# A change to a kernel

A Trainium2 kernel in Tile. Each change is traced through the code before it is run; then its result is given, and at the end why.

## The inputs

From the reference program:

~~~python
D_MODEL = 2048
BATCH = 1
SEQ = 512
DEPTH = 1
CHUNK = 64
PLE_DIM = 256
D_MIX = D_MODEL
RET_WIDTH = D_MIX // 2
DIFF_WIDTH = D_MIX - RET_WIDTH
RET_HEADS = 8
RET_DV = RET_WIDTH // RET_HEADS
RET_DK = RET_DV // 2
DIFF_HEADS = 8
DIFF_DV = DIFF_WIDTH // DIFF_HEADS
DIFF_DH = DIFF_DV // 2
Q_BLOCK = 128
ROPE_BASE = 10000.0
EPS = 1e-6
RET_Q_COLS = RET_HEADS * RET_DK
RET_K_COLS = RET_HEADS * RET_DK
RET_V_COLS = RET_WIDTH
RET_G_COLS = RET_WIDTH
DIFF_Q_COLS = DIFF_HEADS * 2 * DIFF_DH
DIFF_K_COLS = DIFF_HEADS * 2 * DIFF_DH
DIFF_V_COLS = DIFF_WIDTH
DIFF_G_COLS = DIFF_WIDTH
D_IN = RET_Q_COLS + RET_K_COLS + RET_V_COLS + RET_G_COLS + DIFF_Q_COLS + DIFF_K_COLS + DIFF_V_COLS + DIFF_G_COLS
kernel_name = 'hybrid_retention_diffattn_layer'
F32 = jnp.float32
_first_inputs = setup_inputs
_narrow_inputs = setup_inputs
~~~

The reference program's inputs, by name, type and shape:

~~~text
x: float32 [1, 512, 2048]
p: float32 [1, 1, 512, 256]
attn_norm: float32 [1, 2048]
w_in: float32 [1, 2048, 7168]
ret_gn: float32 [1, 1024]
diff_qn: float32 [1, 64]
diff_kn: float32 [1, 64]
diff_lq1: float32 [1, 64]
diff_lk1: float32 [1, 64]
diff_lq2: float32 [1, 64]
diff_lk2: float32 [1, 64]
diff_subln: float32 [1, 128]
w_out: float32 [1, 2048, 2048]
ple_norm: float32 [1, 2048]
w_ple_gate: float32 [1, 2048, 2048]
w_ple_proj: float32 [1, 256, 2048]
~~~

## The kernel

This version passes the check below.

~~~python
from collections import deque
from contextlib import ExitStack
import numpy as np
import concourse.bass as bass
import concourse.tile as tile
from concourse import mybir
from concourse.masks import make_identity
from concourse._compat import with_exitstack
F32 = mybir.dt.float32
F32R = mybir.dt.float32r
AF = mybir.ActivationFunctionType
ALU = mybir.AluOpType
AX = mybir.AxisListType
P = 128
S = 512
D = 2048
KB = D // P
EPS = 1e-6
CW = 256
OFF_RQ, OFF_RK, OFF_RV, OFF_RG = 0, 512, 1024, 2048
OFF_DQ, OFF_DK, OFF_DV, OFF_DG = 3072, 4096, 5120, 6144
NEG = -1.0e30
def f(ap):
    return ap.bitcast(F32)
@with_exitstack
def tile_layer(
    ctx: ExitStack,
    tc: tile.TileContext,
    xT: bass.AP,
    pT: bass.AP,
    w_in: bass.AP,
    w_out: bass.AP,
    w_gate: bass.AP,
    w_proj: bass.AP,
    cols: bass.AP,
    lams: bass.AP,
    cosT: bass.AP,
    sinT: bass.AP,
    decay: bass.AP,
    outT: bass.AP,
):
    nc = tc.nc
    PSUM = bass.MemoryType.PSUM
    const = ctx.enter_context(tc.tile_pool(name="const", bufs=1))
    upool = ctx.enter_context(tc.tile_pool(name="upool", bufs=1))
    wpool = ctx.enter_context(tc.tile_pool(name="wpool", bufs=4))
    onp = ctx.enter_context(tc.tile_pool(name="onp", bufs=1))
    tmp = ctx.enter_context(tc.tile_pool(name="tmp", bufs=2))
    small = ctx.enter_context(tc.tile_pool(name="small", bufs=4))
    ps = ctx.enter_context(tc.tile_pool(name="ps", bufs=1, space=PSUM))
    def bank(tag, bufs, name):
        return ps.tile([P, S], F32, tag=tag, name=name, bufs=bufs)
    nc.scalar.preload_act_table_set("natural_log_exp_and_others")
    ident = const.tile([P, P], F32, name="ident")
    make_identity(nc, ident)
    ones = const.tile([P, P], F32R, name="ones")
    nc.vector.memset(f(ones), 1.0)
    bd = const.tile([P, P], F32R, name="bd")
    nc.vector.memset(f(bd), 0.0)
    nc.vector.memset(f(bd)[0:64, 0:64], 1.0)
    nc.vector.memset(f(bd)[64:128, 64:128], 1.0)
    ct = const.tile([P, 43], F32, name="ct")
    nc.scalar.dma_start(ct, cols)
    g_attn, g_ple, g_ret = ct[:, 0:16], ct[:, 16:32], ct[:, 32:40]
    g_dk = ct[:, 41:42]
    lt = const.tile([P, 4, 64], F32, name="lt")
    nc.scalar.dma_start(lt, lams)
    g_dq = const.tile([P, 1], F32, name="g_dq")
    nc.vector.tensor_scalar(g_dq, ct[:, 40:41], 0.125, None, ALU.mult)
    g_sub = const.tile([P, 1], F32, name="g_sub")
    nc.vector.tensor_scalar(g_sub, ct[:, 42:43], 0.8, None, ALU.mult)
    lsum = const.tile([P, 2], F32, name="lsum")
    lpr = const.tile([P, 2, 64], F32, name="lpr")
    nc.vector.tensor_tensor(lpr[:, 0, :], lt[:, 0, :], lt[:, 1, :], ALU.mult)
    nc.vector.tensor_tensor(lpr[:, 1, :], lt[:, 2, :], lt[:, 3, :], ALU.mult)
    nc.vector.tensor_reduce(lsum, lpr, AX.X, ALU.add)
    lexp = const.tile([P, 2], F32, name="lexp")
    nc.scalar.activation(lexp, lsum, AF.Exp)
    lam = const.tile([P, 1], F32, name="lam")
    nc.vector.tensor_tensor(lam, lexp[:, 0:1], lexp[:, 1:2], ALU.subtract)
    nc.vector.tensor_scalar(lam, lam, 0.2, None, ALU.add)
    coef = const.tile([P, 2], F32, name="coef")
    labs = const.tile([P, 1], F32, name="labs")
    nc.vector.scalar_tensor_tensor(labs, lam, -1.0, lam, ALU.mult, ALU.max)
    nc.vector.tensor_scalar(labs, labs, 1.0, None, ALU.max)
    nc.vector.reciprocal(coef[:, 0:1], labs)
    nc.vector.scalar_tensor_tensor(coef[:, 1:2], lam, -1.0, coef[:, 0:1], ALU.mult, ALU.mult)
    eps_d = const.tile([P, 1], F32, name="eps_d")
    nc.vector.tensor_scalar(eps_d, coef[:, 0:1], coef[:, 0:1], EPS, ALU.mult, ALU.mult)
    nc.vector.tensor_scalar(eps_d, eps_d, 2.0**-62, None, ALU.max)
    thr = const.tile([P, 1], F32, name="thr")
    nc.vector.tensor_scalar(thr, coef[:, 0:1], 0.5, 2.0**64, ALU.min, ALU.mult)
    nc.vector.tensor_scalar(thr, thr, thr, None, ALU.mult)
    def split(hi, lo, src, gain=None):
        if gain is None:
            nc.scalar.activation(hi, src, AF.Copy)
            nc.vector.tensor_tensor(lo, src, f(hi), ALU.subtract)
        else:
            nc.scalar.activation(hi, src, AF.Copy, scale=gain)
            nc.vector.scalar_tensor_tensor(lo, src, gain, f(hi), ALU.mult, ALU.subtract)
    def mm3(out, ah, al, bh, bl, start, stop):
        nc.tensor.matmul(out, lhsT=ah, rhs=bh, start=start, stop=False, skip_group_check=True)
        nc.tensor.matmul(out, lhsT=ah, rhs=bl, start=False, stop=False, skip_group_check=True)
        nc.tensor.matmul(out, lhsT=al, rhs=bh, start=False, stop=stop, skip_group_check=True)
    def wchunk(wd, n0, nk, name, first=False):
        wv = wd.rearrange("(kb p) n -> p kb n", p=P)
        for k0 in range(0, nk, 4):
            kn = min(4, nk - k0)
            with tc.high_priority():
                raw = wpool.tile([P, 4, CW], F32, tag="wraw", name=f"wr_{name}_{k0}", bufs=2)
                step = 2 if first and k0 == 0 else kn
                for s in range(0, kn, step):
                    nc.sync.dma_start(raw[:, s:s + step, :], wv[:, k0 + s:k0 + s + step, n0:n0 + CW])
            for s in range(0, kn, 2):
                with tc.high_priority():
                    wh = wpool.tile([P, 2, CW], F32R, tag="whi", name=f"wh_{name}_{k0 + s}")
                    wl = wpool.tile([P, 2, CW], F32R, tag="wlo", name=f"wl_{name}_{k0 + s}")
                    split(wh, wl, raw[:, s:s + 2, :])
                yield k0 + s, wh, wl
    steps = deque()
    def run(job):
        for _ in job:
            if steps:
                step = steps.popleft()
                if step is not None:
                    step()
    def flush():
        while steps:
            step = steps.popleft()
            if step is not None:
                step()
    def proj_fm(wd, n0, nk, mh, ml, name, done, tag=("acc", 4), first=False):
        acc = [bank(*tag, f"acc_{name}_{j}") for j in range(2)]
        for k0, wh, wl in wchunk(wd, n0, nk, name, first):
            for s in range(2):
                k = k0 + s
                for j in range(2):
                    c = slice(j * P, (j + 1) * P)
                    mm3(acc[j], wh[:, s, c], wl[:, s, c], mh[k], ml[k], k == 0, k == nk - 1)
            if k0 + 2 < nk:
                yield
        done(acc)
        yield
    u_hi, u_lo = [], []
    rcol = const.tile([P, 4], F32, name="rcol")
    R1 = const.tile([P, S], F32, name="R1")
    def proj_v(n0, pool, name, done, first=False):
        acc = [bank("acc", 4, f"acc_{name}_{j}") for j in range(2)]
        for k0, wh, wl in wchunk(w_in, n0, KB, name, first):
            for s in range(2):
                k = k0 + s
                for t in range(4):
                    c = slice(t * P, (t + 1) * P)
                    o = acc[t // 2][:, (t % 2) * CW:(t % 2 + 1) * CW]
                    mm3(o, u_hi[k][:, c], u_lo[k][:, c], wh[:, s, :], wl[:, s, :],
                        k == 0 and t % 2 == 0, k == KB - 1)
            if k0 + 2 < KB:
                yield
        vh = pool.tile([P, 4, CW], F32R, tag="vh", name=f"vh_{name}")
        vl = pool.tile([P, 4, CW], F32R, tag="vl", name=f"vl_{name}")
        for t in range(4):
            o = acc[t // 2][:, (t % 2) * CW:(t % 2 + 1) * CW]
            split(vh[:, t, :], vl[:, t, :], o, rcol[:, t:t + 1])
        done(vh, vl)
        yield
    def rsqrt(y, z, ss, scale):
        nc.scalar.activation(y, ss, AF.Ln, scale=scale)
        nc.scalar.activation(y, y, AF.Exp, scale=-0.5)
        nc.scalar.activation(z, y, AF.Square)
        nc.vector.scalar_tensor_tensor(z, ss, -0.5 * scale, z, ALU.mult, ALU.mult)
    with ExitStack() as st:
        xp = st.enter_context(tc.tile_pool(name="xp", bufs=1))
        ssum = xp.tile([P, S], F32, name="ssum")
        for k in range(KB):
            xt = xp.tile([P, S], F32, tag=f"xt{k}", name=f"xt{k}")
            nc.scalar.dma_start(xt, xT[k * P:(k + 1) * P, :])
            uh = upool.tile([P, S], F32R, tag=f"uh{k}", name=f"uh{k}")
            ul = upool.tile([P, S], F32R, tag=f"ul{k}", name=f"ul{k}")
            split(uh, ul, xt, g_attn[:, k:k + 1])
            u_hi.append(uh)
            u_lo.append(ul)
            sq = ssum if k == 0 else tmp.tile([P, S], F32, tag="sq", name=f"xsq{k}")
            nc.scalar.activation(sq, xt, AF.Square)
            if k:
                nc.vector.tensor_tensor(ssum, ssum, sq, ALU.add)
        sh = tmp.tile([P, S], F32R, tag="hi", name="s1h", bufs=1)
        sl = tmp.tile([P, S], F32R, tag="lo", name="s1l", bufs=1)
        split(sh, sl, ssum)
    def row_norm():
        def rms_inv(out, src, a, y, z):
            nc.vector.tensor_scalar(a, src, 1.0 / D, EPS, ALU.mult, ALU.add)
            rsqrt(y, z, a, 1.0)
            nc.vector.scalar_tensor_tensor(out, z, 1.5, y, ALU.add, ALU.mult)
        pc = bank("tp", 1, "rc_ps")
        for t in range(4):
            c = slice(t * P, (t + 1) * P)
            nc.tensor.matmul(pc[:, 2 * t:2 * t + 2], lhsT=sh[:, c], rhs=ones[:, 0:2],
                             start=True, stop=False, skip_group_check=True)
            nc.tensor.matmul(pc[:, 2 * t:2 * t + 2], lhsT=sl[:, c], rhs=ones[:, 0:2],
                             start=False, stop=True, skip_group_check=True)
        pr = bank("o", 1, "r1_ps")
        nc.tensor.matmul(pr, lhsT=ones, rhs=sh, start=True, stop=False)
        nc.tensor.matmul(pr, lhsT=ones, rhs=sl, start=False, stop=True)
        rms_inv(rcol, pc[:, 0:8].rearrange("p (t two) -> p t two", two=2)[:, :, 0],
                *(small.tile([P, 4], F32, tag="sts", name=f"rc{i}") for i in range(3)))
        rms_inv(R1, pr, tmp.tile([P, S], F32, tag="t0", name="r1a"),
                tmp.tile([P, S], F32, tag="y", name="r1y", bufs=1),
                tmp.tile([P, S], F32, tag="sq", name="r1z"))
    def squares(src, eps, name, pool=tmp, bufs=1):
        sq = pool.tile([P, S], F32, tag="sq", name=f"sq_{name}", bufs=2)
        nc.scalar.activation(sq, src, AF.Square)
        sh = pool.tile([P, S], F32R, tag="hi", name=f"sqh_{name}", bufs=bufs)
        sl = pool.tile([P, S], F32R, tag="lo", name=f"sql_{name}", bufs=bufs)
        nc.vector.tensor_scalar(sh, sq, eps, None, ALU.add)
        nc.vector.scalar_tensor_tensor(sl, sq, eps, f(sh), ALU.add, ALU.subtract)
        return sq, sh, sl
    def normed(t, sq, sel, width, tag, name, cut=None):
        z, sh, sl = sq
        ss = bank(tag, 1, f"ss_{name}")
        nc.tensor.matmul(ss, lhsT=sel, rhs=sh, start=True, stop=False)
        nc.tensor.matmul(ss, lhsT=sel, rhs=sl, start=False, stop=True)
        y = tmp.tile([P, S], F32, tag="y", name=f"y_{name}", bufs=1)
        rsqrt(y, z, ss, 1.0 / width)
        if cut is not None:
            nc.vector.scalar_tensor_tensor(y, ss, cut, y, ALU.is_lt, ALU.mult)
        nc.vector.tensor_tensor(t, t, y, ALU.mult)
        nc.vector.scalar_tensor_tensor(t, z, 1.5, t, ALU.add, ALU.mult)
    on_d = [onp.tile([P, S], F32, tag=f"ond{h}", name=f"ond{h}") for h in range(8)]
    A0, A1 = slice(0, 64), slice(64, 128)
    with ExitStack() as st:
        dp = st.enter_context(tc.tile_pool(name="dp", bufs=2))
        def stack_q(t, h):
            qa = dp.tile([P, S], F32R, tag="qa", name=f"qa{h}")
            qb = dp.tile([P, S], F32R, tag="qb", name=f"qb{h}")
            nc.scalar.activation(qa[A0], t[A0], AF.Copy, scale=g_dq[A0])
            nc.scalar.activation(qb[A1], t[A1], AF.Copy, scale=g_dq[A1])
            nc.vector.scalar_tensor_tensor(qa[A1], t[A0], g_dq[A0], f(qa)[A0], ALU.mult, ALU.subtract)
            nc.vector.scalar_tensor_tensor(qb[A0], t[A1], g_dq[A1], f(qb)[A1], ALU.mult, ALU.subtract)
            return qa, qb
        def stack_k(t, h):
            k0 = dp.tile([P, S], F32R, tag="k0", name=f"k0{h}")
            k1 = dp.tile([P, S], F32R, tag="k1", name=f"k1{h}")
            kl = dp.tile([P, S], F32R, tag="kl", name=f"kl{h}")
            nc.scalar.activation(k0[A0], t[A0], AF.Copy, scale=g_dk[A0])
            nc.scalar.activation(k1[A1], t[A1], AF.Copy, scale=g_dk[A1])
            nc.vector.tensor_copy(k0[A1], f(k0)[A0])
            nc.vector.tensor_copy(k1[A0], f(k1)[A1])
            nc.vector.scalar_tensor_tensor(kl[A0], t[A0], g_dk[A0], f(k0)[A0], ALU.mult, ALU.subtract)
            nc.vector.scalar_tensor_tensor(kl[A1], t[A1], g_dk[A1], f(k1)[A1], ALU.mult, ALU.subtract)
            return k0, k1, kl
        def diff_steps(h, pair):
            own = {}
            j = h % 2
            def scores(b):
                qa, qb = pair["q", j]
                k0, k1, kl = pair["k", j]
                L = (b + 1) * P
                c = slice(b * P, (b + 1) * P)
                sts = small.tile([P, 4], F32, tag="sts", name=f"sts{h}_{b}")
                pt = [dp.tile([P, S], F32, tag=f"p{i}", name=f"p{i}_{h}_{b}") for i in range(2)]
                for i, (qs, ks, half) in enumerate(((qa, k0, A0), (qb, k1, A1))):
                    sc = bank("sc", 2, f"sc{h}_{b}_{i}")
                    nc.tensor.matmul(sc[:, :L], lhsT=qs[:, c], rhs=ks[:, :L], start=True, stop=False)
                    nc.tensor.matmul(sc[:, :L], lhsT=qs[half, c], rhs=kl[half, :L], start=False, stop=True)
                    nc.vector.memset(sc[A0, L - 64:L], NEG)
                    nc.vector.tensor_reduce(sts[:, i:i + 1], sc[:, :L], AX.X, ALU.max, negate=True)
                    nc.scalar.activation(pt[i][:, :L], sc[:, :L], AF.Exp, bias=sts[:, i:i + 1],
                                         accum_out=sts[:, 2 + i:3 + i])
                rs = small.tile([P, 2], F32, tag="rs", name=f"rs{h}_{b}")
                nc.vector.reciprocal(rs, sts[:, 2:4])
                nc.vector.tensor_tensor(rs, rs, coef, ALU.mult)
                nc.scalar.activation(pt[0][:, :L], pt[0][:, :L], AF.Copy, scale=rs[:, 0:1])
                nc.vector.scalar_tensor_tensor(pt[0][:, :L], pt[1][:, :L], rs[:, 1:2], pt[0][:, :L],
                                               ALU.mult, ALU.add)
                own[b] = pt[0]
            def turn(b):
                if b == 0:
                    own["ath"] = dp.tile([P, 13 * P], F32R, tag="ath", name=f"ath{h}")
                    own["atl"] = dp.tile([P, 13 * P], F32R, tag="atl", name=f"atl{h}")
                L = (b + 1) * P
                tr = bank("tp", 1, f"tr{h}_{b}")
                for kb in range(b + 1):
                    nc.tensor.transpose(tr[:, kb * P:(kb + 1) * P], own[b][:, kb * P:(kb + 1) * P], ident)
                trv = tr[:, :L].rearrange("p (k q) -> p k q", q=P)
                hv, lv = (own[n].rearrange("p (x q) -> p x q", q=P)[:, b:b + 3 * b + 1:3, :]
                          for n in ("ath", "atl"))
                split(hv, lv, trv)
            def values():
                vh, vl = pair["v"]
                o = bank("o", 1, f"od{h}")
                hc = slice(j * P, (j + 1) * P)
                for kb in range(4):
                    c = slice((kb * 3 + kb) * P, (kb * 3 + 4) * P)
                    mm3(o[:, kb * P:], vh[:, kb, hc], vl[:, kb, hc], own["ath"][:, c], own["atl"][:, c],
                        kb == 0, kb == 3)
                nc.scalar.activation(on_d[h], o, AF.Copy)
                own["sq"] = squares(on_d[h], eps_d, f"d{h}", dp, 2)
            def norm():
                normed(on_d[h], own["sq"], ones, P, ("tp", "o")[j], f"d{h}", cut=thr)
            return scores, turn, values, norm
        def pair_jobs(hp):
            pair = {}
            def v_done(vh, vl):
                pair["v"] = vh, vl
            def qk_done(which, stack):
                def done(acc):
                    pre = []
                    for j in range(2):
                        t = tmp.tile([P, S], F32, tag="t0", name=f"t0_{which}{hp}_{j}")
                        nc.vector.tensor_tensor(t, acc[j], R1, ALU.mult)
                        pre.append(t)
                    sqs = [squares(pre[0], EPS, f"{which}{hp}_0")]
                    def step(j):
                        if j:
                            sqs.append(squares(pre[1], EPS, f"{which}{hp}_1"))
                        normed(pre[j], sqs[j], bd, 64, ("tp", "o")[j], f"{which}{hp}_{j}")
                        pair[which, j] = stack(pre[j], 2 * hp + j)
                    steps.extend([None, lambda: step(0), lambda: step(1)])
                    if which == "k":
                        queue_heads()
                return done
            def queue_heads():
                (sa, ta, va, na), (sb, tb, vb, nb) = (diff_steps(2 * hp + j, pair) for j in range(2))
                def both(*fs):
                    return lambda: [g(*x) for g, *x in fs]
                steps.extend([None, None, lambda: sa(0), lambda: sb(0)])
                for b in range(1, 4):
                    steps.extend([both((ta, b - 1), (sa, b)), both((tb, b - 1), (sb, b))])
                steps.extend([lambda: ta(3), lambda: tb(3), va, vb, na, nb])
            return (lambda first: proj_v(OFF_DV + hp * CW, dp, f"dv{hp}", v_done, first),
                    lambda first: proj_fm(w_in, OFF_DQ + hp * CW, KB, u_hi, u_lo, f"dq{hp}",
                                          qk_done("q", stack_q), ("sc", 2) if first else ("acc", 4), first),
                    lambda first: proj_fm(w_in, OFF_DK + hp * CW, KB, u_hi, u_lo, f"dk{hp}",
                                          qk_done("k", stack_k)))
        for hp in range(4):
            jv, jq, jk = pair_jobs(hp)
            if hp == 0:
                a, b = jv(True), jq(True)
                for i in range(KB // 2):
                    if i == KB // 2 - 1:
                        row_norm()
                    next(a)
                    next(b)
                run(jk(False))
            else:
                run(jq(False))
                run(jk(False))
                run(jv(False))
        ahead = []
        for off, name in ((OFF_RQ, "rq0"), (OFF_RK, "rk0")):
            run(proj_fm(w_in, off, KB, u_hi, u_lo, name, ahead.append))
        flush()
    onr_pool = ctx.enter_context(tc.tile_pool(name="onr", bufs=1))
    on_r = [onr_pool.tile([P, S], F32, tag=f"onr{h}", name=f"onr{h}") for h in range(8)]
    with ExitStack() as st:
        rp = st.enter_context(tc.tile_pool(name="rp", bufs=2))
        rc = st.enter_context(tc.tile_pool(name="rc", bufs=1))
        cr = rc.tile([P, S], F32, name="cr")
        sr = rc.tile([P, S], F32, name="sr")
        nc.sync.dma_start(cr, cosT)
        nc.sync.dma_start(sr, sinT)
        nc.vector.tensor_tensor(cr, cr, R1, ALU.mult)
        nc.vector.tensor_tensor(sr, sr, R1, ALU.mult)
        def rope(acc, name):
            zs = tmp.tile([P, S], F32, tag="sq", name=f"zs_{name}")
            t = tmp.tile([P, S], F32, tag="t0", name=f"rt_{name}")
            for a in range(4):
                b = a ^ 1
                nc.scalar.activation(zs[32 * a:32 * a + 32], acc[32 * b:32 * b + 32], AF.Copy)
            nc.vector.tensor_tensor(t, acc, cr, ALU.mult)
            nc.vector.tensor_tensor(zs, zs, sr, ALU.mult)
            nc.vector.tensor_tensor(t, t, zs, ALU.add)
            return t
        def ret_steps(h, qkv):
            own = {}
            (qd, ql, half), ks = qkv["q", h], qkv["k", h]
            vh, vl = qkv["v"]
            hc = slice((h % 2) * P, (h % 2 + 1) * P)
            def scores(k0):
                if k0 == 0:
                    own["dec"] = rp.tile([P, S], F32, tag="dec", name=f"dec{h}")
                    nc.sync.dma_start(own["dec"], decay[h])
                for kb in (k0, k0 + 1):
                    N = S - kb * P
                    c = slice(kb * P, (kb + 1) * P)
                    sc = bank("sc", 2, f"rs{h}_{kb}")
                    nc.tensor.matmul(sc[:, :N], lhsT=ks[:, c], rhs=qd[:, kb * P:], start=True, stop=False)
                    nc.tensor.matmul(sc[:, :N], lhsT=ks[half, c], rhs=ql[half, kb * P:], start=False, stop=True)
                    sf = rp.tile([P, S], F32, tag="sf", name=f"sf{h}_{kb}")
                    sh = rp.tile([P, S], F32R, tag="sh", name=f"sh{h}_{kb}")
                    sl = rp.tile([P, S], F32R, tag="sl", name=f"sl{h}_{kb}")
                    nc.vector.tensor_tensor(sf[:, :N], sc[:, :N], own["dec"][:, :N], ALU.mult)
                    split(sh[:, :N], sl[:, :N], sf[:, :N])
                    own[kb] = sh, sl
            def values(k0):
                if k0 == 0:
                    own["o"] = bank("o", 1, f"or{h}")
                o = own["o"]
                for kb in (k0, k0 + 1):
                    N = S - kb * P
                    sh, sl = own[kb]
                    mm3(o[:, kb * P:], vh[:, kb, hc], vl[:, kb, hc], sh[:, :N], sl[:, :N], kb == 0, kb == 3)
                if k0:
                    nc.scalar.activation(on_r[h], o, AF.Copy)
                    own["sq"] = squares(on_r[h], EPS, f"r{h}")
            def norm():
                normed(on_r[h], own["sq"], ones, P, "tp", f"r{h}")
            return scores, values, norm
        pending = []
        def queue_ret(h, qkv):
            s, v, n = ret_steps(h, qkv)
            last = pending.pop() if pending else None
            def first():
                if last:
                    last[0](2)
                s(0)
            def second():
                if last:
                    last[1]()
            def third():
                v(0)
                s(2)
            steps.extend([first, second, third, None])
            pending.append((v, n))
        for g in range(2):
            qkv = {}
            def q_done(acc, g=g, qkv=qkv):
                for j in range(2):
                    t = rope(acc[j], f"q{g}_{j}")
                    ql = rc.tile([P, S], F32R, tag=f"ql{j}", name=f"ql{g}_{j}")
                    for i, (half, oth) in enumerate(((A0, A1), (A1, A0))):
                        qd = rc.tile([P, S], F32R, tag=f"qd{j}{i}", name=f"qd{g}_{j}{i}")
                        nc.scalar.activation(qd[half], t[half], AF.Copy)
                        nc.vector.tensor_copy(qd[oth], f(qd)[half])
                        nc.vector.tensor_tensor(ql[half], t[half], f(qd)[half], ALU.subtract)
                        qkv["q", 4 * g + 2 * j + i] = qd, ql, half
            def k_done(acc, g=g, qkv=qkv):
                for j in range(2):
                    t = rope(acc[j], f"k{g}_{j}")
                    for i, (half, oth) in enumerate(((A0, A1), (A1, A0))):
                        ks = rc.tile([P, S], F32R, tag=f"ks{j}{i}", name=f"ks{g}_{j}{i}")
                        nc.scalar.activation(ks[half], t[half], AF.Copy)
                        nc.vector.tensor_tensor(ks[oth], t[half], f(ks)[half], ALU.subtract)
                        qkv["k", 4 * g + 2 * j + i] = ks
            if g == 0:
                q_done(ahead[0])
                k_done(ahead[1])
            else:
                run(proj_fm(w_in, OFF_RQ + g * CW, KB, u_hi, u_lo, f"rq{g}", q_done))
                run(proj_fm(w_in, OFF_RK + g * CW, KB, u_hi, u_lo, f"rk{g}", k_done))
            for hp in range(2 * g, 2 * g + 2):
                def v_done(vh, vl, hp=hp, qkv=qkv):
                    mine = {**qkv, "v": (vh, vl)}
                    steps.append(None)
                    queue_ret(2 * hp, mine)
                    queue_ret(2 * hp + 1, mine)
                run(proj_v(OFF_RV + hp * CW, rp, f"rv{hp}", v_done))
        v, n = pending.pop()
        steps.extend([lambda: v(2), None, n])
        ahead = []
        for i in range(2):
            run(proj_fm(w_in, OFF_DG + i * CW, KB, u_hi, u_lo, f"g8_{i}", ahead.append))
        flush()
    mixp = ctx.enter_context(tc.tile_pool(name="mixp", bufs=1))
    m_hi, m_lo = [None] * KB, [None] * KB
    def gates(off, on, gain, base, ahead=()):
        def gate(n, ag):
            for j in range(2):
                h = 2 * n + j
                g = tmp.tile([P, S], F32, tag="t0", name=f"g{base}_{h}")
                nc.vector.tensor_tensor(g, ag[j], R1, ALU.mult)
                nc.scalar.activation(g, g, AF.Silu)
                nc.vector.scalar_tensor_tensor(g, on[h], gain(h), g, ALU.mult, ALU.mult)
                b = base + h
                m_hi[b] = mixp.tile([P, S], F32R, tag=f"mh{b}", name=f"mh{b}")
                m_lo[b] = mixp.tile([P, S], F32R, tag=f"ml{b}", name=f"ml{b}")
                split(m_hi[b], m_lo[b], g)
        for n in range(4):
            if n < len(ahead):
                gate(n, ahead[n])
            else:
                run(proj_fm(w_in, off + n * CW, KB, u_hi, u_lo, f"g{base}_{n}",
                            lambda acc, n=n: gate(n, acc)))
    gates(OFF_DG, on_d, lambda h: g_sub, 8, ahead)
    gates(OFF_RG, on_r, lambda h: g_ret[:, h:h + 1], 0)
    h_hi, h_lo, h_sb = [], [], []
    ssum = small.tile([P, S], F32, name="ssum2", bufs=1)
    def residual(n, ao):
        for j in range(2):
            b = 2 * n + j
            pool, tag = (onp, f"ond{b}") if b < 8 else (onr_pool, f"onr{b - 8}")
            ht = pool.tile([P, S], F32, tag=tag, name=f"h{b}")
            nc.scalar.dma_start(ht, xT[b * P:(b + 1) * P, :])
            nc.vector.tensor_tensor(ht, ao[j], ht, ALU.add)
            hh = upool.tile([P, S], F32R, tag=f"uh{b}", name=f"hh{b}")
            hl = upool.tile([P, S], F32R, tag=f"ul{b}", name=f"hl{b}")
            split(hh, hl, ht, g_ple[:, b:b + 1])
            sq = ssum if b == 0 else tmp.tile([P, S], F32, tag="sq", name=f"hsq{b}")
            nc.scalar.activation(sq, ht, AF.Square)
            if b:
                nc.vector.tensor_tensor(ssum, ssum, sq, ALU.add)
            h_hi.append(hh)
            h_lo.append(hl)
            h_sb.append(ht)
    for n in range(8):
        run(proj_fm(w_out, n * CW, KB, m_hi, m_lo, f"o{n}", lambda acc, n=n: residual(n, acc)))
    p_hi, p_lo = [], []
    for k in range(2):
        pt = tmp.tile([P, S], F32, tag="t0", name=f"pt{k}")
        nc.scalar.dma_start(pt, pT[k * P:(k + 1) * P, :])
        ph = mixp.tile([P, S], F32R, tag=f"mh{8 + k}", name=f"ph{k}")
        pl = mixp.tile([P, S], F32R, tag=f"ml{8 + k}", name=f"pl{k}")
        split(ph, pl, pt)
        p_hi.append(ph)
        p_lo.append(pl)
    sh = tmp.tile([P, S], F32R, tag="hi", name="s2h", bufs=1)
    sl = tmp.tile([P, S], F32R, tag="lo", name="s2l", bufs=1)
    split(sh, sl, ssum)
    pr = bank("tp", 1, "r2_ps")
    nc.tensor.matmul(pr, lhsT=ones, rhs=sh, start=True, stop=False)
    nc.tensor.matmul(pr, lhsT=ones, rhs=sl, start=False, stop=True)
    a2 = tmp.tile([P, S], F32, tag="t0", name="a2")
    nc.vector.tensor_scalar(a2, pr, 1.0 / D, EPS, ALU.mult, ALU.add)
    y2 = tmp.tile([P, S], F32, tag="y", name="y2", bufs=1)
    z2 = tmp.tile([P, S], F32, tag="sq", name="z2")
    nc.scalar.preload_act_table_set("natural_log_exp_and_others")
    rsqrt(y2, z2, a2, 1.0)
    nc.vector.scalar_tensor_tensor(R1, z2, 1.5, y2, ALU.add, ALU.mult)
    def output(n, ag):
        pp = [bank("sc", 2, f"pp{n}_{j}") for j in range(2)]
        for k0, wh, wl in wchunk(w_proj, n * CW, 2, f"pp{n}"):
            for k in range(2):
                for j in range(2):
                    c = slice(j * P, (j + 1) * P)
                    mm3(pp[j], wh[:, k, c], wl[:, k, c], p_hi[k], p_lo[k], k == 0, k == 1)
        for j in range(2):
            b = 2 * n + j
            g = tmp.tile([P, S], F32, tag="t0", name=f"fg{b}")
            nc.vector.tensor_tensor(g, ag[j], R1, ALU.mult)
            nc.scalar.activation(g, g, AF.Sigmoid)
            nc.vector.tensor_tensor(g, pp[j], g, ALU.mult)
            nc.vector.tensor_tensor(h_sb[b], h_sb[b], g, ALU.add)
            nc.sync.dma_start(outT[b * P:(b + 1) * P, :], h_sb[b])
    for n in range(8):
        run(proj_fm(w_gate, n * CW, KB, h_hi, h_lo, f"pg{n}", lambda acc, n=n: output(n, acc)))
def _tables():
    pos = np.arange(S, dtype=np.float32)
    inv = np.float32(10000.0) ** (-np.arange(32, dtype=np.float32) / np.float32(32))
    ang = (pos[:, None] * inv[None, :].astype(np.float32)).astype(np.float32)
    cos, sin = np.cos(ang).T, np.sin(ang).T
    cosT = np.concatenate([cos, cos, cos, cos], 0).astype(np.float32)
    sinT = np.concatenate([-sin, sin, -sin, sin], 0).astype(np.float32)
    j = np.arange(P)[:, None]
    i = np.arange(S)[None, :]
    lg = np.log1p(-np.exp2(-5.0 - np.arange(8)))
    dec = np.exp(np.abs(i - j)[None] * lg[:, None, None]) * 64.0 ** -0.5
    dec = np.where((j // 64 <= i // 64)[None], dec, 0.0).astype(np.float32)
    return np.ascontiguousarray(cosT), np.ascontiguousarray(sinT), np.ascontiguousarray(dec)
def kernel(**inputs):
    import concourse.bacc as _bacc
    from concourse.bass_utils import run_bass_kernel_spmd as _run
    a = {n: np.asarray(v) for n, v in inputs.items()}
    def blocks(v):
        return v.reshape(-1, P).T
    def twice(v):
        return np.concatenate([v, v]).reshape(P, 1)
    cols = np.concatenate(
        [blocks(a["attn_norm"][0]), blocks(a["ple_norm"][0]), blocks(a["ret_gn"][0]),
         twice(a["diff_qn"][0]), twice(a["diff_kn"][0]), a["diff_subln"][0].reshape(P, 1)], 1)
    lams = np.stack([a["diff_lq1"][0], a["diff_lk1"][0], a["diff_lq2"][0], a["diff_lk2"][0]])
    lams = np.broadcast_to(lams[None], (P, 4, 64))
    cosT, sinT, dec = _tables()
    arrays = {
        "xT": a["x"][0].T, "pT": a["p"][0, 0].T, "w_in": a["w_in"][0], "w_out": a["w_out"][0],
        "w_gate": a["w_ple_gate"][0], "w_proj": a["w_ple_proj"][0],
        "cols": cols, "lams": lams, "cosT": cosT, "sinT": sinT, "decay": dec,
    }
    arrays = {n: np.ascontiguousarray(v) for n, v in arrays.items()}
    nc = _bacc.Bacc("TRN2", target_bir_lowering=False, num_devices=1)
    args = [
        nc.dram_tensor(n, v.shape, mybir.dt.from_np(v.dtype), kind="ExternalInput").ap()
        for n, v in arrays.items()
    ]
    args.append(nc.dram_tensor("outT", (D, S), F32, kind="ExternalOutput").ap())
    with tile.TileContext(nc) as tc:
        tile_layer(tc, *args)
    r = _run(nc, [arrays], core_ids=[0])
    return np.ascontiguousarray(r.results[0]["outT"].T).reshape(1, S, D)
~~~

## The check

Each version is built for the chip and then run in the instruction-level simulator with its race detector on. The run must end, and the outputs must be finite and agree with the reference within bounds. A version can fail by a data race, a semaphore race, a deadlock, NaN or inf, wrong values, a read of memory that it has not written, or a refusal by the build. The simulator fills memory that was never written with NaN and refuses most reads of bytes that still belong to an earlier tile. Tile gives a tile its slot at its first write; tiles of one tag take their slots in the order in which the code first writes them, while other ready work may be reordered; a deadlock over slots is found when the kernel is built. The race detector takes semaphore waits and drains, with what follows from them, as order. Queue order serves between TensorE's matmuls and transposes, except in the row-tile case below; on another engine it does not order a compute instruction's write after an earlier compute instruction's read, whatever the distance. It also counts as data races, when nothing orders them, two engines on one PSUM bank and 32-partition quadrant, reads included; two matmuls from different row tiles of one tiling mode into one bank and quadrant; and two Pool instructions in which different Q7 cores both read or both write the same 16 partitions, the cores being counted from each operand's start partition. A wait on an engine's compute instruction covers its earlier compute instructions. Most reads of SBUF or PSUM bytes last written under another tensor's name are refused, padding included.

## Change 1, to the kernel above

~~~diff
--- before.py
+++ after.py
@@ -60,11 +60,11 @@
     nc.vector.memset(f(bd)[0:64, 0:64], 1.0)
     nc.vector.memset(f(bd)[64:128, 64:128], 1.0)
     ct = const.tile([P, 43], F32, name="ct")
-    nc.scalar.dma_start(ct, cols)
+    nc.sync.dma_start(ct, cols)
     g_attn, g_ple, g_ret = ct[:, 0:16], ct[:, 16:32], ct[:, 32:40]
     g_dk = ct[:, 41:42]
     lt = const.tile([P, 4, 64], F32, name="lt")
-    nc.scalar.dma_start(lt, lams)
+    nc.gpsimd.dma_start(lt, lams)
     g_dq = const.tile([P, 1], F32, name="g_dq")
     nc.vector.tensor_scalar(g_dq, ct[:, 40:41], 0.125, None, ALU.mult)
     g_sub = const.tile([P, 1], F32, name="g_sub")
@@ -144,8 +144,8 @@
     u_hi, u_lo = [], []
     rcol = const.tile([P, 4], F32, name="rcol")
     R1 = const.tile([P, S], F32, name="R1")
-    def proj_v(n0, pool, name, done, first=False):
-        acc = [bank("acc", 4, f"acc_{name}_{j}") for j in range(2)]
+    def proj_v(n0, name, done, tag=("acc", 4), first=False):
+        acc = [bank(*tag, f"acc_{name}_{j}") for j in range(2)]
         for k0, wh, wl in wchunk(w_in, n0, KB, name, first):
             for s in range(2):
                 k = k0 + s
@@ -156,41 +156,28 @@
                         k == 0 and t % 2 == 0, k == KB - 1)
             if k0 + 2 < KB:
                 yield
+        done(acc)
+        yield
+    def split_v(acc, pool, name):
         vh = pool.tile([P, 4, CW], F32R, tag="vh", name=f"vh_{name}")
         vl = pool.tile([P, 4, CW], F32R, tag="vl", name=f"vl_{name}")
         for t in range(4):
             o = acc[t // 2][:, (t % 2) * CW:(t % 2 + 1) * CW]
             split(vh[:, t, :], vl[:, t, :], o, rcol[:, t:t + 1])
-        done(vh, vl)
-        yield
+        return vh, vl
     def rsqrt(y, z, ss, scale):
         nc.scalar.activation(y, ss, AF.Ln, scale=scale)
         nc.scalar.activation(y, y, AF.Exp, scale=-0.5)
         nc.scalar.activation(z, y, AF.Square)
         nc.vector.scalar_tensor_tensor(z, ss, -0.5 * scale, z, ALU.mult, ALU.mult)
-    with ExitStack() as st:
-        xp = st.enter_context(tc.tile_pool(name="xp", bufs=1))
-        ssum = xp.tile([P, S], F32, name="ssum")
-        for k in range(KB):
-            xt = xp.tile([P, S], F32, tag=f"xt{k}", name=f"xt{k}")
-            nc.scalar.dma_start(xt, xT[k * P:(k + 1) * P, :])
-            uh = upool.tile([P, S], F32R, tag=f"uh{k}", name=f"uh{k}")
-            ul = upool.tile([P, S], F32R, tag=f"ul{k}", name=f"ul{k}")
-            split(uh, ul, xt, g_attn[:, k:k + 1])
-            u_hi.append(uh)
-            u_lo.append(ul)
-            sq = ssum if k == 0 else tmp.tile([P, S], F32, tag="sq", name=f"xsq{k}")
-            nc.scalar.activation(sq, xt, AF.Square)
-            if k:
-                nc.vector.tensor_tensor(ssum, ssum, sq, ALU.add)
-        sh = tmp.tile([P, S], F32R, tag="hi", name="s1h", bufs=1)
-        sl = tmp.tile([P, S], F32R, tag="lo", name="s1l", bufs=1)
-        split(sh, sl, ssum)
-    def row_norm():
+    def row_norm(ssum):
         def rms_inv(out, src, a, y, z):
             nc.vector.tensor_scalar(a, src, 1.0 / D, EPS, ALU.mult, ALU.add)
             rsqrt(y, z, a, 1.0)
             nc.vector.scalar_tensor_tensor(out, z, 1.5, y, ALU.add, ALU.mult)
+        sh = tmp.tile([P, S], F32R, tag="hi", name="s1h", bufs=1)
+        sl = tmp.tile([P, S], F32R, tag="lo", name="s1l", bufs=1)
+        split(sh, sl, ssum)
         pc = bank("tp", 1, "rc_ps")
         for t in range(4):
             c = slice(t * P, (t + 1) * P)
@@ -225,6 +212,32 @@
             nc.vector.scalar_tensor_tensor(y, ss, cut, y, ALU.is_lt, ALU.mult)
         nc.vector.tensor_tensor(t, t, y, ALU.mult)
         nc.vector.scalar_tensor_tensor(t, z, 1.5, t, ALU.add, ALU.mult)
+    with ExitStack() as st:
+        xp = st.enter_context(tc.tile_pool(name="xp", bufs=1))
+        ssum = xp.tile([P, S], F32, name="ssum")
+        def load_x(k):
+            with tc.high_priority():
+                xt = xp.tile([P, S], F32, tag=f"xt{k}", name=f"xt{k}")
+                nc.sync.dma_start(xt, xT[k * P:(k + 1) * P, :])
+                uh = upool.tile([P, S], F32R, tag=f"uh{k}", name=f"uh{k}")
+                ul = upool.tile([P, S], F32R, tag=f"ul{k}", name=f"ul{k}")
+                split(uh, ul, xt, g_attn[:, k:k + 1])
+            u_hi.append(uh)
+            u_lo.append(ul)
+            sq = ssum if k == 0 else tmp.tile([P, S], F32, tag="sq", name=f"xsq{k}")
+            nc.scalar.activation(sq, xt, AF.Square)
+            if k:
+                nc.vector.tensor_tensor(ssum, ssum, sq, ALU.add)
+        start = []
+        a = proj_v(OFF_DV, "dv0", start.append, first=True)
+        b = proj_fm(w_in, OFF_DQ, KB, u_hi, u_lo, "dq0", start.append, ("sc", 2), True)
+        for i in range(KB // 2):
+            load_x(2 * i)
+            load_x(2 * i + 1)
+            if i == KB // 2 - 1:
+                row_norm(ssum)
+            next(a)
+            next(b)
     on_d = [onp.tile([P, S], F32, tag=f"ond{h}", name=f"ond{h}") for h in range(8)]
     A0, A1 = slice(0, 64), slice(64, 128)
     with ExitStack() as st:
@@ -259,12 +272,12 @@
                 sts = small.tile([P, 4], F32, tag="sts", name=f"sts{h}_{b}")
                 pt = [dp.tile([P, S], F32, tag=f"p{i}", name=f"p{i}_{h}_{b}") for i in range(2)]
                 for i, (qs, ks, half) in enumerate(((qa, k0, A0), (qb, k1, A1))):
-                    sc = bank("sc", 2, f"sc{h}_{b}_{i}")
-                    nc.tensor.matmul(sc[:, :L], lhsT=qs[:, c], rhs=ks[:, :L], start=True, stop=False)
-                    nc.tensor.matmul(sc[:, :L], lhsT=qs[half, c], rhs=kl[half, :L], start=False, stop=True)
+                    sc = bank("sc", 2, f"sc{h}_{b}_{i}")[:, :L]
+                    nc.tensor.matmul(sc, lhsT=qs[:, c], rhs=ks[:, :L], start=True, stop=False)
+                    nc.tensor.matmul(sc, lhsT=qs[half, c], rhs=kl[half, :L], start=False, stop=True)
                     nc.vector.memset(sc[A0, L - 64:L], NEG)
-                    nc.vector.tensor_reduce(sts[:, i:i + 1], sc[:, :L], AX.X, ALU.max, negate=True)
-                    nc.scalar.activation(pt[i][:, :L], sc[:, :L], AF.Exp, bias=sts[:, i:i + 1],
+                    nc.vector.tensor_reduce(sts[:, i:i + 1], sc, AX.X, ALU.max, negate=True)
+                    nc.scalar.activation(pt[i][:, :L], sc, AF.Exp, bias=sts[:, i:i + 1],
                                          accum_out=sts[:, 2 + i:3 + i])
                 rs = small.tile([P, 2], F32, tag="rs", name=f"rs{h}_{b}")
                 nc.vector.reciprocal(rs, sts[:, 2:4])
@@ -300,8 +313,8 @@
             return scores, turn, values, norm
         def pair_jobs(hp):
             pair = {}
-            def v_done(vh, vl):
-                pair["v"] = vh, vl
+            def v_done(acc):
+                pair["v"] = split_v(acc, dp, f"dv{hp}")
             def qk_done(which, stack):
                 def done(acc):
                     pre = []
@@ -315,7 +328,7 @@
                             sqs.append(squares(pre[1], EPS, f"{which}{hp}_1"))
                         normed(pre[j], sqs[j], bd, 64, ("tp", "o")[j], f"{which}{hp}_{j}")
                         pair[which, j] = stack(pre[j], 2 * hp + j)
-                    steps.extend([None, lambda: step(0), lambda: step(1)])
+                    steps.extend([None, None, lambda: step(0), lambda: step(1)])
                     if which == "k":
                         queue_heads()
                 return done
@@ -327,28 +340,21 @@
                 for b in range(1, 4):
                     steps.extend([both((ta, b - 1), (sa, b)), both((tb, b - 1), (sb, b))])
                 steps.extend([lambda: ta(3), lambda: tb(3), va, vb, na, nb])
-            return (lambda first: proj_v(OFF_DV + hp * CW, dp, f"dv{hp}", v_done, first),
-                    lambda first: proj_fm(w_in, OFF_DQ + hp * CW, KB, u_hi, u_lo, f"dq{hp}",
-                                          qk_done("q", stack_q), ("sc", 2) if first else ("acc", 4), first),
-                    lambda first: proj_fm(w_in, OFF_DK + hp * CW, KB, u_hi, u_lo, f"dk{hp}",
-                                          qk_done("k", stack_k)))
+            return v_done, qk_done("q", stack_q), qk_done("k", stack_k)
         for hp in range(4):
-            jv, jq, jk = pair_jobs(hp)
+            v_done, q_done, k_done = pair_jobs(hp)
             if hp == 0:
-                a, b = jv(True), jq(True)
-                for i in range(KB // 2):
-                    if i == KB // 2 - 1:
-                        row_norm()
-                    next(a)
-                    next(b)
-                run(jk(False))
+                v_done(start[0])
+                q_done(start[1])
             else:
-                run(jq(False))
-                run(jk(False))
-                run(jv(False))
+                run(proj_fm(w_in, OFF_DQ + hp * CW, KB, u_hi, u_lo, f"dq{hp}", q_done))
+            run(proj_fm(w_in, OFF_DK + hp * CW, KB, u_hi, u_lo, f"dk{hp}", k_done))
+            if hp:
+                run(proj_v(OFF_DV + hp * CW, f"dv{hp}", v_done))
         ahead = []
         for off, name in ((OFF_RQ, "rq0"), (OFF_RK, "rk0")):
             run(proj_fm(w_in, off, KB, u_hi, u_lo, name, ahead.append))
+        run(proj_v(OFF_RV, "rv0", ahead.append, ("sc", 2)))
         flush()
     onr_pool = ctx.enter_context(tc.tile_pool(name="onr", bufs=1))
     on_r = [onr_pool.tile([P, S], F32, tag=f"onr{h}", name=f"onr{h}") for h in range(8)]
@@ -449,12 +455,15 @@
                 run(proj_fm(w_in, OFF_RQ + g * CW, KB, u_hi, u_lo, f"rq{g}", q_done))
                 run(proj_fm(w_in, OFF_RK + g * CW, KB, u_hi, u_lo, f"rk{g}", k_done))
             for hp in range(2 * g, 2 * g + 2):
-                def v_done(vh, vl, hp=hp, qkv=qkv):
-                    mine = {**qkv, "v": (vh, vl)}
+                def v_done(acc, hp=hp, qkv=qkv):
+                    mine = {**qkv, "v": split_v(acc, rp, f"rv{hp}")}
                     steps.append(None)
                     queue_ret(2 * hp, mine)
                     queue_ret(2 * hp + 1, mine)
-                run(proj_v(OFF_RV + hp * CW, rp, f"rv{hp}", v_done))
+                if hp == 0:
+                    v_done(ahead[2])
+                else:
+                    run(proj_v(OFF_RV + hp * CW, f"rv{hp}", v_done))
         v, n = pending.pop()
         steps.extend([lambda: v(2), None, n])
         ahead = []
~~~

### Trace

1. Hunks in order.
- `ct` load moves to sync, `lt` load to gpsimd; both F32 to F32.
- `proj_v` takes a `tag` and hands `acc` to `done`; `split_v` makes `vh`/`vl`.
- The x loop leaves its old place; `row_norm(ssum)` now makes `s1h`/`s1l` (tags hi, lo, bufs=1).
- New block: `load_x` interleaved with dv0 (acc) and dq0 (sc); pool `xp` closes after it.
- `sc` is pre-sliced `[:, :L]`.
- `v_done` calls `split_v` into `dp`; `qk_done` queues 4 steps instead of 3.
- Loop over hp uses `start[0]`, `start[1]`.
- rv0 is projected into two sc banks before `flush()`; retention hp 0 uses `ahead[2]`.

2. DMA moves. `lt` is a plain copy of a contiguous [128,4,64] array, legal from GpSimd; `ct` is written before `g_dq` and `split(..., g_attn)` through tile dependencies. Closed.

3. Start block. Trip i=0: `load_x(0)`, `load_x(1)` append u[0], u[1]; `next(a)` runs k0=0 (k=0,1) and yields since 2<16. Trip 3: u[6], u[7], k0=6. Trip 7: u[14], u[15], `row_norm(ssum)` after the last add, then `next(a)` runs k0=14, skips the inner yield (16<16 false), calls `start.append(acc)` and yields; `next(b)` likewise. So start = [dv0, dq0]. `rcol` and `R1` are written in `row_norm` before `split_v` and `done` read them. `ssum` is read inside `xp`. PSUM: acc 2, sc 2, tp, o; total tags stay 4+2+1+1 = 8. Weight tags: wraw holds at most one live tile per generator at bufs=2, each fully split by its second yield. `xp` is 17 × 2 KiB and `onp` has tiles only later; no new overlap with `dp`. Nothing fails here.

4. Pre-sliced `sc`: `sc[A0, L-64:L]` lies inside `[:, :L]`; the addresses equal the old ones for L = 128..512.

5. Step queue. Every projection yields 8 times (7 inner, 1 after `done`), so each `run` pops 8; the eighth pop follows `done`. Name q steps Q = [N,N,q0,q1], k steps K = [N,N,k0,k1], heads H1..H16 = N,N,sa0,sb0,(ta0 sa1),(tb0 sb1),(ta1 sa2),(tb1 sb2),(ta2 sa3),(tb2 sb3),ta3,tb3,va,vb,na,nb. A pair adds 24 entries; hp≥1 pops 24.
- hp 0: Q queued; dk0 pops 4, idles 3, `done` queues K+H (20), pop 8 takes N. Left 19: N,k0,k1,H1..H16.
- dq1: pops 1-7 N,k0,k1,H1..H4; `done` appends Q; pop 8 H5. Left H6..H16,Q.
- dk1: pops 1-7 H6..H12; `done` appends K,H'; pop 8 H13 (va). Left H14,H15,H16,Q,K,H'.
- dv1: pops 1-7 vb,na,nb,N,N,q0,q1; `done` runs `split_v`; pop 8 N. Left N,k0,k1,H' = 19, the same state as after hp 0.

6. Does the longer queue break tag t0 (bufs=2)? `done` of dq1 writes two `pre` tiles in t0; their readers q0, q1 are now emitted in dv1 pops 6-7. But `done` of dk1 writes two further t0 tiles, `t0_k1_0`, `t0_k1_1`, earlier, at the end of dk1. Four live t0 tiles against 2 slots. The count is checked against the passing code: there Q and K have 3 entries. dk0 leaves 18: N,k0... precisely [N,k0,k1,H] = 19 less pop 8 = k0,k1,H1..H16. dq1 pops k0,k1,H1..H5, then H6. dk1 pops H7..H13, `done`, H14. dv1 pops H15,H16,N,q0,q1,N,k0, then k1. So the passing code also writes the k `pre` tiles before q0/q1 are emitted. This is resolved by scheduling: `t0_k1_*` get slots at first write, which waits for the release of `t0_q1_*`, and q0/q1 need only tags sq, hi, lo, y, tp/o, qa/qb. None of those has an earlier-written tile that depends on `t0_k1`: the earlier users (va, vb, na, nb of the prior pair) depend on prior data only. The dk1 acc banks stay held meanwhile; dv1 takes the two acc slots freed by dq1. In the new order the same chain holds: q0/q1 come before k0/k1, and qa/qb have 2 slots freed by the prior pair's scores. No cycle.

7. vh/vl in `dp` (bufs=2): `split_v` for dv1 follows vb of pair 0, and va of pair 1 runs in dk2 pop 8, after dv1. `pair["v"]` is set before use. Closed by trace order.

8. Tail after hp 3, queue N,k0,k1,H1..H16. rq0 takes acc slots freed by dk3 (release needs the t0 writes, which need q0/q1 of pair 3, emitted earlier): pops N,k0,k1,H1..H4, then H5. rk0 takes dv3's slots: pops H6..H12, then H13. All `scores` steps (last in H10) are therefore emitted before rv0 begins. Left: vb, na, nb.

9. Question: does rv0 in `("sc", 2)` starve a later sc user? rv0 writes both sc banks first at k=0, after `sc7_3_1` in code order, so it waits for those two releases, which depend on earlier work only. During rv0 the pops are vb (bank o, dp sq/hi/lo), na (tp), nb (o, y): no sc tile. `flush()` finds an empty queue. All eight banks: acc 4 (rq0, rk0), sc 2 (rv0), tp and o cycling. The next sc tile is `rs0_0` in `ret_steps.scores`, queued by `v_done(ahead[2])` after `mine = {**qkv, "v": split_v(acc, rp, ...)}`, which reads both banks. `split_v` needs `rp` vh/vl (space freed when `dp` closes, needing vb/na/nb only) and `rcol`. Released before scores need it; no cycle.

10. rv0 accumulation: `start` at k==0 and t even clears each bank's bits; t odd overwrites columns 256..511 where bits are clear, as the Trainium skill's "PSUM — Partial Sum Buffer" states for disjoint columns in one bank. The tag does not alter this.

11. Retention queue. hp 0: N + 8 steps queued with no pop. rv1 pops 7 (N, f,s,t,N of h0, f,s of h1), `done` writes the second vh/vl slot and appends 9, pop 8 t(h1). Left N + 9 = 10. Old code: rv0 pop 8 took N, rv1 left 1+9-1 = 9; the queue now lags by one. rq1 pops 7 (N,N,h2's four,f(h3)), then `q_done` writes new `qd`/`ql` in `rc` (bufs=1) while t(h3), holding `s(2)`, is emitted in rk1 pop 1. The new tile waits for the old one's release. Do s(2) of h3 and the rest need anything behind it? They need sc, sf/sh/sl, o: none first written by `q_done`. `rope` uses t0 and sq: j=1's `t` is held until `qd10`/`qd11` free; `zs` releases promptly. `squares` in v(2) of h3 comes later than s(2). The old order likewise had t(h3) after `q_done` (pop 8 then was t(h3)). `k_done` at the end of rk1 follows all h3 scores. rv2's `split_v` reuses rv0's slot, last read by v(2) of h1, long emitted. rv3's reuses rv1's, read by v(2) of h3 in f(h4), popped in rv3 before `done`. The `g8_0` and `g8_1` projections drain the rest inside the pools. Closed.

12. Space: the tags in `dp`, `rp` and `tmp` are unchanged; `xp` lives longer but still closes before `dp` opens. Arithmetic is untouched.

13. Weighing. No read precedes its write, no slot cycle was found, no new operand is illegal. The riskiest new access is rv0 holding both sc banks across the pool boundary; it is closed by all diff `scores` being emitted before rv0 begins and by `split_v(acc, rp, ...)` in `v_done(ahead[2])` preceding the first retention score. A residual risk is a build-time slot deadlock from reordering. The forecast is a pass.

Verdict before the run: it passes the check (chance of passing: 80 in 100).

### Result

The version passed the check.

## Why change 1 passed

A near version failed with a data race:

~~~text
PsumBankConflict: PSUM bank conflict (core 0): PE WRITE(sc0_0_1043) and the earlier PE WRITE(sc0_0_1043) both use PSUM bank 4, partitions 0-31, and nothing orders them: the earlier instruction is PE instruction #476 and engine PE is only synchronized with PE instructions through #438. PSUM collision: two Tensor Engine matmuls from different row tiles (stationary operands at SBUF partitions 0 and 64, tiling mode 64x128) write the same PSUM bank quadrant (partitions 0-127 and 0-127) without ordering. The PE array runs different row tiles of one tiling mode concurrently; on trn2 this is NRT error 1004 (PSUM_COLLISION) at 4 or more fp32 columns per matmul and silently wrong sums at 1-2 columns.
[cut]
~~~

From that version to this one:

~~~diff
--- before.py
+++ after.py
@@ -272,18 +272,11 @@
                 sts = small.tile([P, 4], F32, tag="sts", name=f"sts{h}_{b}")
                 pt = [dp.tile([P, S], F32, tag=f"p{i}", name=f"p{i}_{h}_{b}") for i in range(2)]
-                if b < 2:
-                    sc = bank("sc", 2, f"sc{h}_{b}")
-                    sc = [sc[:, i * 256:i * 256 + L] for i in range(2)]
-                else:
-                    sc = [bank("sc", 2, f"sc{h}_{b}_{i}")[:, :L] for i in range(2)]
                 for i, (qs, ks, half) in enumerate(((qa, k0, A0), (qb, k1, A1))):
-                    nc.tensor.matmul(sc[i], lhsT=qs[:, c], rhs=ks[:, :L], start=True, stop=False,
-                                     skip_group_check=True)
-                    nc.tensor.matmul(sc[i], lhsT=qs[half, c], rhs=kl[half, :L], start=False, stop=True,
-                                     skip_group_check=True)
-                for i in range(2):
-                    nc.vector.memset(sc[i][A0, L - 64:L], NEG)
-                    nc.vector.tensor_reduce(sts[:, i:i + 1], sc[i], AX.X, ALU.max, negate=True)
-                    nc.scalar.activation(pt[i][:, :L], sc[i], AF.Exp, bias=sts[:, i:i + 1],
+                    sc = bank("sc", 2, f"sc{h}_{b}_{i}")[:, :L]
+                    nc.tensor.matmul(sc, lhsT=qs[:, c], rhs=ks[:, :L], start=True, stop=False)
+                    nc.tensor.matmul(sc, lhsT=qs[half, c], rhs=kl[half, :L], start=False, stop=True)
+                    nc.vector.memset(sc[A0, L - 64:L], NEG)
+                    nc.vector.tensor_reduce(sts[:, i:i + 1], sc, AX.X, ALU.max, negate=True)
+                    nc.scalar.activation(pt[i][:, :L], sc, AF.Exp, bias=sts[:, i:i + 1],
                                          accum_out=sts[:, 2 + i:3 + i])
                 rs = small.tile([P, 2], F32, tag="rs", name=f"rs{h}_{b}")
~~~

The easiest place to break it was `scores`. The second matmul of each trip, `lhsT=qs[half, c], rhs=kl[half, :L]`, has 64 rows: partition 0 for `qa` (`A0`) and partition 64 for `qb` (`A1`). These are two row tiles of one tiling mode.

The line that keeps this right is `sc = bank("sc", 2, f"sc{h}_{b}_{i}")[:, :L]` inside the loop over `i`. Each row tile gets its own full-bank tile. A slot is handed on only after its `tensor_reduce` and `Exp` readers release it, which orders the next matmul by a wait.

The near version packed both halves into `sc{h}_{b}` for `b < 2`. For `sc0_0` (L = 128) they wrote columns 0-127 and 256-383 of bank 4. The message gives stationary partitions 0 and 64, mode 64x128, which fits those two `half` matmuls. Only queue order lay between them, and disjoint columns did not help.

The rule comes from the message and agrees with the Trainium skill, "PSUM — Partial Sum Buffer": different row tiles of one tiling mode must not write one bank and quadrant unsynchronized, which gives error 1004 at 4 or more fp32 columns per matmul. Before the change, the same per-`i` tile protected these lines. Behaviour on the chip: not run.

The trace in hindsight. Step 6 holds a false sentence: "None of those has an earlier-written tile that depends on `t0_k1`". `done` of dk1 calls `squares(pre[0], ...)` at once, so `sqh_k1_0` and `sql_k1_0`, made from `t0_k1_0`, are written in code before the hi and lo tiles (bufs=1) of step q1. Step q1 therefore waits for the two `ss` matmuls of step k0, which come after it in code. There is still no cycle: `t0_k1_0` needs only the slot that `t0_q1_0` frees after q0, and those matmuls need only `sqh_k1_0`, `sql_k1_0` and the tp bank, so they can go ahead of q1. The passing code had the same order. The queue counts recompute: 19 left after each pair in step 5, 18 in step 6, and 10 against 9 in step 11. Steps 8 and 9 carried the forecast, by showing that every `scores` step precedes rv0 and that `split_v` precedes `rs0_0`.

Step 4 closed the `sc` hunk on "the addresses equal the old ones". It did not test the two 64-row matmuls against the row-tile rule, which is the risk the near version shows. Which acc slots rq0 and rk0 receive in step 8 was a guess. The result settles the slot-deadlock doubt of steps 6 and 13: the build found no cycle over t0, sc or `qd`/`ql`.

To carry over. When a change slices, merges or re-tags PSUM score tiles, list the start partition of each matmul with fewer than 128 rows. Check that two row tiles of one tiling mode never write the same bank and quadrant with only queue order between them, even at disjoint columns.
